# A change to a kernel

A Trainium2 kernel in raw Bass for eight cores. Each change is traced through the code before it is run; then its result is given, and at the end why.

## The inputs

From the reference program:

~~~python
D_MODEL = 2048
BATCH = 4
SEQ = 2048
DEPTH = 2
BRANCH_WIDTH = 1024
N_BRANCH = 3
CONV_A_WIDTH = 3
POOL_WINDOWS = (2, 4, 8, 16)
N_POOL_GROUPS = len(POOL_WINDOWS)
POOL_GROUP_WIDTH = BRANCH_WIDTH // N_POOL_GROUPS
CONV_C_WIDTH = 31
PLE_DIM = 256
RMS_EPS = 1e-6
LN_EPS = 1e-5
N_BRANCH_SLICES = 9
IN_COLS = N_BRANCH_SLICES * BRANCH_WIDTH + N_BRANCH * D_MODEL
kernel_name = "hybrid_conv_pool_conformer_gated_merge"
def setup_inputs(seed: int = 0) -> dict:
    key = jax.random.key(seed)
    ks = jax.random.split(key, 16)
    f32 = jnp.float32
    d, e = D_MODEL, BRANCH_WIDTH
    nrm = lambda k, shape, scale: jax.random.normal(k, shape, f32) * scale
    return {
        "x": nrm(ks[0], (BATCH, SEQ, d), 1.0),
        "p": nrm(ks[1], (DEPTH, BATCH, SEQ, PLE_DIM), 1.0),
        "norm_g": 1.0 + nrm(ks[2], (DEPTH, d), 0.05),
        "w_in": nrm(ks[3], (DEPTH, d, IN_COLS), d ** -0.5),
        "conv_a_w": nrm(ks[4], (DEPTH, CONV_A_WIDTH, e), CONV_A_WIDTH ** -0.5),
        "pool_w": nrm(ks[5], (DEPTH, N_POOL_GROUPS, POOL_GROUP_WIDTH, POOL_GROUP_WIDTH), POOL_GROUP_WIDTH ** -0.5),
        "pool_scale": 1.0 + nrm(ks[6], (DEPTH, e), 0.1),
        "conv_c_w": nrm(ks[7], (DEPTH, CONV_C_WIDTH, e), CONV_C_WIDTH ** -0.5),
        "conv_c_b": nrm(ks[8], (DEPTH, e), 0.02),
        "ln_c_g": 1.0 + nrm(ks[9], (DEPTH, e), 0.05),
        "ln_c_b": nrm(ks[10], (DEPTH, e), 0.02),
        "w_branch_out": nrm(ks[11], (DEPTH, N_BRANCH, e, d), e ** -0.5),
        "w_o": nrm(ks[12], (DEPTH, d, d), d ** -0.5),
        "w_ple_gate": nrm(ks[13], (DEPTH, d, d), d ** -0.5),
        "w_ple_proj": nrm(ks[14], (DEPTH, PLE_DIM, d), PLE_DIM ** -0.5),
        "final_norm_g": 1.0 + nrm(ks[15], (d,), 0.05),
    }
~~~

## The kernel

This version passes the check below. Parts that the changes do not touch are left out, as marked.

~~~python
from contextlib import ExitStack
from collections import deque
import numpy as np
import concourse.bass as bass
import concourse.mybir as mybir
from concourse.bass_utils import run_bass_kernel_spmd
F32 = mybir.dt.float32
BF16 = mybir.dt.bfloat16
AF = mybir.ActivationFunctionType
ALU = mybir.AluOpType
D = 2048
E = 1024
SEQ = 2048
BATCH = 4
DEPTH = 2
PLE = 256
IN_COLS = 15360
HALO = 62
TOK = 1024
TL = TOK + HALO
NCORES = 8
RMS_EPS = 1e-6
LN_EPS = 1e-5
NPAR = 48 + 2 * 304 + 2
C_RMS_EPS = 48 + 2 * 304
ENGS = ("pe", "act", "dve", "pool", "sp")
# ... lines 27 to 44 left out
class Sched:
# ... lines 46 to 49 left out
    def _add_dep(self, op, dep):
# ... lines 51 to 55 left out
        if not dep.is_dma:
            dep.signal = True
    def op(self, eng, meth, kw=None, reads=(), writes=(), dma_sem=None):
        o = Op(eng, meth, kw)
        if dma_sem is not None:
            o.is_dma = True
            o.dsem = dma_sem
            self.dma_counts[dma_sem] = self.dma_counts.get(dma_sem, 0) + 16
            o.dcount = self.dma_counts[dma_sem]
        for r in reads:
            self._add_dep(o, r.writer)
        for w in writes:
            self._add_dep(o, w.writer)
            for rd in w.readers.values():
                self._add_dep(o, rd)
        for w in writes:
            w.writer = o
            w.readers = {}
        for r in reads:
            r.readers[id(o) if o.is_dma else o.eng] = o
        self.ops[eng].append(o)
        return o
# ... lines 78 to 131 left out
        self.lo, self.n, self.nt = lo, n, nt
R_L = [
# ... lines 134 to 137 left out
R_POOL = [Rng(15, 357, 3), Rng(45, 347, 3)]
R_FINAL = Rng(62, 512, 2)
def _par_base(l):
    return 48 + l * 304
def build_program(depth_run=DEPTH):
    nc = bass.Bass("TRN2", target_bir_lowering=False)
    xT = nc.dram_tensor("xT", [D, TL], F32, kind="ExternalInput").ap()
    pT = nc.dram_tensor("pT", [DEPTH, PLE, TL], F32, kind="ExternalInput").ap()
    par_d = nc.dram_tensor("par", [128, NPAR], F32, kind="ExternalInput").ap()
    icnt_d = nc.dram_tensor("icnt", [128, 64], F32, kind="ExternalInput").ap()
    w_in = nc.dram_tensor("w_in", [DEPTH, D, IN_COLS], F32, kind="ExternalInput").ap()
    pool_w = nc.dram_tensor("pool_w", [DEPTH, 4, 256, 256], F32, kind="ExternalInput").ap()
    w_bo = nc.dram_tensor("w_branch_out", [DEPTH, 3, E, D], F32, kind="ExternalInput").ap()
    w_o = nc.dram_tensor("w_o", [DEPTH, D, D], F32, kind="ExternalInput").ap()
    w_pg = nc.dram_tensor("w_ple_gate", [DEPTH, D, D], F32, kind="ExternalInput").ap()
    w_pp = nc.dram_tensor("w_ple_proj", [DEPTH, PLE, D], F32, kind="ExternalInput").ap()
    h_keep = nc.dram_tensor("h_keep", [6 * 128, TL], F32, kind="Internal").ap()
    outT = nc.dram_tensor("outT", [D, TOK], F32, kind="ExternalOutput").ap()
    S = Sched(nc)
    dma_names = ["x0", "x1", "x2", "x3", "x4", "x5", "x6", "x7", "x8", "x9", "x10", "x11", "icnt", "w0", "w1", "w2", "w3", "par", "p", "hw0", "hw1", "hw2", "hw3", "hw4", "hw5", "hr0", "hr1", "hr2", "hr3", "hr4", "hr5", "ring0", "ring1", "side0", "side1", ] + ["late0", "late1", "lates0", "lates1"] + [f"out{i}" for i in range(24)]
    def ACT(out, in_, func, reads, writes, **kw):
        S.op("act", "activation", dict(out=out, in_=in_, func=func, **kw), reads, writes)
    def TT(out, in0, in1, op, reads, writes):
        S.op("dve", "tensor_tensor", dict(out=out, in0=in0, in1=in1, op=op), reads, writes)
    def TS(out, in0, s1, s2, op0, op1, reads, writes):
        kw = dict(out=out, in0=in0, scalar1=s1, scalar2=s2, op0=op0)
        if op1 is not None:
            kw["op1"] = op1
        S.op("dve", "tensor_scalar", kw, reads, writes)
    def STT(out, in0, scalar, in1, op0, op1, reads, writes):
        S.op("dve", "scalar_tensor_tensor", dict(out=out, in0=in0, scalar=scalar, in1=in1, op0=op0, op1=op1), reads, writes)
    def RECIP(out, in_, reads, writes):
        S.op("dve", "reciprocal", dict(out=out, in_=in_), reads, writes)
    def MM(out, lhsT, rhs, start, stop, reads, writes):
        S.op("pe", "matmul", dict(out=out, lhsT=lhsT, rhs=rhs, start=start, stop=stop), reads, writes)
    def DMA(eng, out, in_, reads, writes, sem):
        S.op(eng, "dma_start", dict(out=out, in_=in_), reads, writes, dma_sem=sem)
    with ExitStack() as es:
        ec = es.enter_context
        h = ec(nc.sbuf_tensor("h", [128, 16, TL], F32))
        xn = ec(nc.sbuf_tensor("xn", [128, 16, TL], BF16))
        acc = ec(nc.sbuf_tensor("acc", [128, 16, TL], BF16))
        yb = ec(nc.sbuf_tensor("yb", [128, 8, TL], BF16))
        ring = ec(nc.sbuf_tensor("ring", [128, 2, 16, 256], BF16))
        side = ec(nc.sbuf_tensor("side", [128, 2, 2, 256], BF16))
        pTs = ec(nc.sbuf_tensor("pTs", [128, 2, TL], BF16))
        par = ec(nc.sbuf_tensor("par_s", [128, NPAR], F32))
        icnt = ec(nc.sbuf_tensor("icnt_s", [128, 64], F32))
        ones = ec(nc.sbuf_tensor("ones_s", [128, 128], BF16))
        tmp16 = ec(nc.sbuf_tensor("tmp16", [128, 16], F32))
        Tt = ec(nc.sbuf_tensor("Tt", [128, 6, TL], F32))
        psa = ec(nc.psum_tensor("psa", [128, 8, 512], F32))
        s_pe, s_act, s_dve, s_pool, s_sp = [ec(nc.semaphore(n)) for n in ("s_pe", "s_act", "s_dve", "s_pool", "s_sp")]
        dlist = [ec(nc.semaphore(f"d{i}")) for i in range(len(dma_names))]
        dsems = dict(zip(dma_names, dlist))
        r_bank = [Res(f"bank{i}") for i in range(8)]
        r_h = [[Res(f"h{k}a"), Res(f"h{k}b")] for k in range(16)]
        r_keep = [Res(f"keep{k}") for k in range(6)]
        r_xn = [Res(f"xn{k}") for k in range(16)]
        r_acc = [Res(f"acc{k}") for k in range(16)]
        r_yb = [Res(f"yb{k}") for k in range(8)]
        r_ring = [Res("ring0"), Res("ring1")]
        r_side = [Res("side0"), Res("side1")]
        r_p = Res("p")
        r_par = Res("par")
        r_icnt = Res("icnt")
        r_ones = Res("ones")
        r_tmp16 = Res("tmp16")
        r_Ta = [Res(f"T{i}a") for i in range(6)]
# ... lines 207 to 209 left out
        def bg(n):
            for _ in range(min(n, len(bgq))):
                bgq.popleft()()
        def VH(i):
            k = 12 + i // 2
            v = h[:, k, :].bitcast(BF16)
            return v[:, (i % 2) * TL:(i % 2 + 1) * TL], [r_h[k][i % 2]]
        def TF(i):
            return Tt[:, i, :], [r_Ta[i], r_Tb[i]]
        def TB(i, half):
            v = Tt[:, i, :].bitcast(BF16)
            return v[:, half * TL:(half + 1) * TL], [r_Ta[i] if half == 0 else r_Tb[i]]
        def v3(ap2d, R):
            return ap2d[:, R.lo:TL].rearrange("p (j n) -> p j n", n=R.n)
        class PGrp:
            def __init__(self, base, nt):
                self.base, self.nt = base, nt
                self.res = r_bank[base:base + nt]
        def pv(g, R):
            return psa[:, g.base:g.base + R.nt, 0:R.n]
        def pcol(c):
            return par[:, c:c + 1]
        state = {"pg": 0, "ring": 0, "side": 0, "reserved": set()}
        def next_pg(nt):
            b = state["pg"]
            for _ in range(8):
                if b + nt > 8:
                    b = 0
                if not (set(range(b, b + nt)) & state["reserved"]):
                    break
                b += nt
            assert b + nt <= 8 and not (set(range(b, b + nt)) & state["reserved"])
            state["pg"] = b + nt
            return PGrp(b, nt)
        def load_main(src2d, kch):
            s = state["ring"]
            state["ring"] ^= 1
            DMA("pool", ring[:, s, 0:kch, :], src2d.rearrange("(k p) c -> p k c", p=128), [], [r_ring[s]], f"ring{s}")
            return s
        def load_main512(src2d):
            s = state["ring"]
            state["ring"] ^= 1
            dst = ring[:, s, :, :].rearrange("p (k a) c -> p k (a c)", a=2)
            DMA("pool", dst, src2d.rearrange("(k p) c -> p k c", p=128), [], [r_ring[s]], f"ring{s}")
            return s
        def load_side(src2d):
            s = state["side"]
            state["side"] ^= 1
            DMA("pool", side[:, s, :, :], src2d.rearrange("(k p) c -> p k c", p=128), [], [r_side[s]], f"side{s}")
            return s
        def mm_group(steps, R, at=None):
            g = next_pg(R.nt)
            ns = len(steps)
            for i, (lhsT, rhs2d, shift, reads) in enumerate(steps):
                if at is not None and i in at:
                    at[i]()
                for tt in range(R.nt):
                    lo = R.lo + tt * R.n + shift
                    MM(psa[:, g.base + tt, 0:R.n], lhsT, rhs2d[:, lo:lo + R.n], (i == 0), (i == ns - 1), reads, g.res)
            return g
        def proj_steps(slot, coff, src, r_src):
            return [(ring[:, slot, k, coff:coff + 128], src[:, k, :], 0, [r_ring[slot], r_src[k]]) for k in range(16)]
        r_x = [[Res(f"x{t}_{i4}") for i4 in range(4)] for t in range(3)]
        r_w0 = [Res(f"w0_{i}") for i in range(4)]
        XT = [(t * 362, t * 362 + 362) for t in range(3)]
        stage = [v.rearrange("p a t -> p (a t)").bitcast(F32)[:, 0:4096].rearrange("p (k c) -> p k c", c=256)
                 for v in (yb[:, :, :], xn[:, 8:16, :])]
        def stage_load(s):
            src = w_in[0][:, 7 * E + s * 256: 7 * E + s * 256 + 256].rearrange("(k p) c -> p k c", p=128)
            for i in range(2):
                DMA("sp", stage[s][:, 8 * i:8 * i + 8, :], src[:, 8 * i:8 * i + 8, :], [], [r_w0[2 * s + i]], f"w{2 * s + i}")
        def x_load(t):
            lo, hi = XT[t]
            for i4 in range(4):
                DMA("sp", h[:, 4 * i4:4 * i4 + 4, lo:hi],
                    xT[512 * i4:512 * i4 + 512, lo:hi].rearrange("(k p) t -> p k t", p=128), [], [r_x[t][i4]], f"x{t * 4 + i4}")
        def stage_cast(s, i, eng):
            dst, src = ring[:, s, 8 * i:8 * i + 8, :], stage[s][:, 8 * i:8 * i + 8, :]
            reads = [r_w0[2 * s + i]] + (r_yb if s == 0 else r_xn[8:16])
            if eng == "act":
                ACT(dst, src, AF.Copy, reads, [r_ring[s]])
            else:
                S.op(eng, "tensor_copy", dict(out=dst, in_=src), reads, [r_ring[s]])
        DMA("sp", par[:, :], par_d, [], [r_par], "par")
        stage_load(0)
        x_load(0)
        stage_load(1)
        x_load(1)
        x_load(2)
        DMA("sp", icnt[:, :], icnt_d, [], [r_icnt], "icnt")
        stage_cast(0, 0, "dve")
        stage_cast(0, 1, "act")
        stage_cast(1, 0, "pool")
        stage_cast(1, 1, "pool")
        S.op("dve", "memset", dict(ap=ones[:, :], constant=1.0), [], [r_ones])
        def rms_sq(k, R):
            if k % 2 == 0:
                sq, r_sq = TB(5, (k // 2) % 2)
                ACT(sq[:, R.lo:TL], h[:, k, R.lo:TL], AF.Square, r_h[k], r_sq)
            else:
                sq, r_sq = TB(4, (k // 2) % 2)
                TT(sq[:, R.lo:TL], h[:, k, R.lo:TL], h[:, k, R.lo:TL], ALU.mult, r_h[k], r_sq)
            return sq, r_sq
# ... lines 313 to 327 left out
        def sq_split(R):
            ssum, r_ss = TF(4)
            hi, r_hi = TB(5, 0)
            lo, r_lo = TB(5, 1)
            ACT(hi[:, R.lo:TL], ssum[:, R.lo:TL], AF.Copy, r_ss, r_hi)
            TT(lo[:, R.lo:TL], ssum[:, R.lo:TL], hi[:, R.lo:TL], ALU.subtract, r_ss + r_hi, r_lo)
            return [(hi, r_hi), (lo, r_lo)]
# ... lines 335 to 339 left out
        def rms_stats(R):
# ... lines 341 to 343 left out
            return rms_finish(g, R)
        def norm_col(l, k):
            return pcol(l * 16 + k)
        def first_gates(l, slots):
            rs, r_rs = TF(4)
            r_rst = [Res(f"rs{t}") for t in range(3)]
            r_xgt = [[Res(f"xg{t}_{k}") for k in range(16)] for t in range(3)]
            r_sgt = [Res(f"sg{c}") for c in range(4)]
            sqv = [v[:, 0:1448].rearrange("p (k n) -> p k n", k=4) for v in
                   (Tt[:, 5, :].bitcast(BF16), pTs[:, :, :].rearrange("p a t -> p (a t)"), Tt[:, 3, :].bitcast(BF16))]
            r_sqv = [r_Ta[5], r_p, r_Ta[3]]
            def w(c, k):
                return ring[:, slots[c // 2], k, (c % 2) * 128:(c % 2) * 128 + 128], [r_ring[slots[c // 2]]]
            def gate_mm(c, t, k, bank):
                lo, hi = XT[t]
                lhsT, r_w = w(c, k)
                MM(psa[:, bank, 0:362], lhsT, acc[:, k, lo:hi], (k == 0), (k == 15), r_w + [r_xgt[t][k], r_acc[k]], [r_bank[bank]])
            def gate_raw(c, t, bank):
                lo, hi = XT[t]
                sg, r_sg = TF(c)
                TT(sg[:, lo:hi], psa[:, bank, 0:362], rs[:, lo:hi], ALU.mult, [r_bank[bank], r_rst[t]] + r_rs, r_sg if c == 3 else [r_sgt[c]])
            def gate_sig(c):
                sg, r_sg = TF(c)
                ACT(sg, sg, AF.Sigmoid, [r_sgt[c]] if c < 3 else r_sg, r_sg)
            def xn_part(t, ks):
                lo, hi = XT[t]
                for k in ks:
                    STT(xn[:, k, lo:hi], h[:, k, lo:hi], norm_col(l, k), rs[:, lo:hi], ALU.mult, ALU.mult,
                        [r_x[t][k // 4], r_par, r_rst[t], r_ring[1]] + r_rs + r_h[k], [r_xn[k]] if t == 2 else [])
            for t, (lo, hi) in enumerate(XT):
                base = 3 * (t % 2)
                sb = 6 + t % 2
                for i4 in range(4):
                    q = (t * 4 + i4) % 3
                    ACT(sqv[q], h[:, 4 * i4:4 * i4 + 4, lo:hi], AF.Square,
                        [r_x[t][i4]] + [r for k in range(4 * i4, 4 * i4 + 4) for r in r_h[k]], [r_sqv[q]])
                    for k in range(4 * i4, 4 * i4 + 4):
                        xg, src, reads = acc[:, k, lo:hi], h[:, k, lo:hi], [r_x[t][i4], r_par] + r_h[k]
                        if k % 4 == 3:
                            ACT(xg, src, AF.Copy, reads, [r_xgt[t][k]], scale=norm_col(l, k))
                        else:
                            TS(xg, src, norm_col(l, k), None, ALU.mult, None, reads, [r_xgt[t][k]])
                        for c in range(2):
                            gate_mm(c, t, k, base + c)
                    for k in range(4 * i4, 4 * i4 + 4):
                        MM(psa[:, sb, 0:362], ones[:, :], sqv[q][:, k % 4, :], (k == 0), (k == 15), [r_ones, r_sqv[q]], [r_bank[sb]])
                    if t:
                        xn_part(t - 1, range(4 * i4, 4 * i4 + 4))
                ACT(rs[:, lo:hi], psa[:, sb, 0:362], AF.Ln, [r_bank[sb], r_par], [r_rst[t]], scale=1.0 / D, bias=pcol(C_RMS_EPS))
                ACT(rs[:, lo:hi], rs[:, lo:hi], AF.Exp, [r_rst[t]], [r_rst[t]], scale=-0.5)
                for k in range(16):
                    gate_mm(2, t, k, base + 2)
                for c in range(3):
                    gate_raw(c, t, base + c)
            for t in range(3):
                for k in range(16):
                    gate_mm(3, t, k, 3 + t)
            xn_part(2, range(16))
            for t in range(3):
                gate_raw(3, t, 3 + t)
            for c in range(4):
                gate_sig(c)
            state["pg"] = 0
        def next_gates(l, slots):
            R = R_L[l][0]
            rs, r_rs = TF(5)
            parts = [r_Ta[5], r_Tb[5]]
            bank = [6, 7, 6]
            def stat(t):
                lo = R.lo + t * R.n
                steps = state["sq_steps"]
                for i, (v, r_v) in enumerate(steps):
                    MM(psa[:, bank[t], 0:R.n], ones[:, :], v[:, lo:lo + R.n], (i == 0), (i == len(steps) - 1), [r_ones] + r_v, [r_bank[bank[t]]])
# ... lines 417 to 449 left out
        for l in range(depth_run):
            R_in, R_out = R_L[l]
            PB = _par_base(l)
            wl = w_in[l]
            LO = R_out.lo
            gate_slots = [0, 1] if l == 0 else [load_main(wl[:, 7 * E + j * 256: 7 * E + j * 256 + 256], 16) for j in range(2)]
            (first_gates if l == 0 else next_gates)(l, gate_slots)
            def merge_branch(b):
                for q in range(4):
                    sgs = []
                    for hpair in range(2):
                        d0c = q * 4 + hpair * 2
                        c0 = 9216 + b * 2048 + d0c * 128
                        slot = load_main(wl[:, c0:c0 + 256], 16)
                        for jj in range(2):
                            g = mm_group(proj_steps(slot, jj * 128, xn, r_xn), R_out)
                            sg, r_sg = TF(hpair * 2 + jj)
                            ACT(v3(sg, R_out), pv(g, R_out), AF.Sigmoid, g.res, r_sg)
                            sgs.append((sg, r_sg))
                            bg(3)
                    slot = load_main512(w_bo[l, b][:, q * 512:(q + 1) * 512])
                    wv = ring[:, slot, :, :].rearrange("p (k a) c -> p k (a c)", a=2)
                    for jj in range(4):
                        d = q * 4 + jj
                        steps = [(wv[:, k, jj * 128:(jj + 1) * 128], yb[:, k, :], 0, [r_ring[slot], r_yb[k]]) for k in range(8)]
                        g = mm_group(steps, R_out)
                        sg, r_sg = sgs[jj]
                        if b == 0:
                            TT(v3(acc[:, d, :], R_out), pv(g, R_out), v3(sg, R_out), ALU.mult, g.res + r_sg, [r_acc[d]])
                        else:
                            t, r_t = TF(4 + (jj % 2))
                            TT(v3(t, R_out), pv(g, R_out), v3(sg, R_out), ALU.mult, g.res + r_sg, r_t)
                            TT(acc[:, d, LO:TL], acc[:, d, LO:TL], t[:, LO:TL], ALU.add, [r_acc[d]] + r_t, [r_acc[d]])
                        bg(1)
# ... lines 484 to 494 left out
            for j in range(4):
                u = [2 * j, 2 * j + 1]
                SG = [TF(u[0] % 4), TF(u[1] % 4)]
                if j >= 2:
                    slot = load_main(wl[:, 7 * E + u[0] * 128: 7 * E + u[0] * 128 + 256], 16)
                    for i in range(2):
                        g = mm_group(proj_steps(slot, i * 128, xn, r_xn), R_in)
                        ACT(v3(SG[i][0], R_in), pv(g, R_in), AF.Sigmoid, g.res, SG[i][1])
                        bg(4)
                slot = load_main(wl[:, 6 * E + u[0] * 128: 6 * E + u[0] * 128 + 256], 16)
                for i in range(2):
                    g = mm_group(proj_steps(slot, i * 128, xn, r_xn), R_in)
                    Vi, r_Vi = VH(u[i])
                    TT(v3(Vi, R_in), pv(g, R_in), v3(SG[i][0], R_in), ALU.mult, g.res + SG[i][1], r_Vi)
# ... lines 509 to 511 left out
            for j in range(4):
                u = [2 * j, 2 * j + 1]
                RA = R_CONV3[l]
                tA = [TF(0), TF(1)]
                cv = [TF(2), TF(3)]
                slot = load_main(wl[:, 0 * E + u[0] * 128: 0 * E + u[0] * 128 + 256], 16)
                for i in range(2):
                    g = mm_group(proj_steps(slot, i * 128, xn, r_xn), RA)
                    ACT(v3(tA[i][0], RA), pv(g, RA), AF.Copy, g.res, tA[i][1])
                    bg(3)
                slot = load_main(wl[:, 2 * E + u[0] * 128: 2 * E + u[0] * 128 + 256], 16)
                for i in range(2):
                    g = mm_group(proj_steps(slot, i * 128, xn, r_xn), RA)
                    cx, r_cx = tA[i]
                    co, r_co = cv[i]
# ... lines 527 to 529 left out
                    for sh in (1, 2):
                        STT(co[:, LO:TL], cx[:, LO - sh:TL - sh], pcol(wc + 2 - sh), co[:, LO:TL], ALU.mult, ALU.add,
                            r_cx + r_co + [r_par], r_co)
                    bg(1)
                slot = load_main(wl[:, 1 * E + u[0] * 128: 1 * E + u[0] * 128 + 256], 16)
                for i in range(2):
                    g = mm_group(proj_steps(slot, i * 128, xn, r_xn), R_out)
                    co, r_co = cv[i]
                    TT(v3(co, R_out), pv(g, R_out), v3(co, R_out), ALU.mult, g.res + r_co, r_co)
                    bg(3)
                slot = load_main(wl[:, 3 * E + u[0] * 128: 3 * E + u[0] * 128 + 256], 16)
                for i in range(2):
                    g = mm_group(proj_steps(slot, i * 128, xn, r_xn), R_out)
                    sz, r_sz = tA[i]
                    co, r_co = cv[i]
# ... lines 545 to 548 left out
            for j in range(4):
                u = [2 * j, 2 * j + 1]
                wlen = 2 ** (j + 1)
                RP = R_POOL[l]
                U = [TF(0), TF(1)]
                XY = [TF(2), TF(3)]
                P = [TB(4, 0), TB(4, 1)]
                slot = load_main(wl[:, 4 * E + u[0] * 128: 4 * E + u[0] * 128 + 256], 16)
                for i in range(2):
                    g = mm_group(proj_steps(slot, i * 128, xn, r_xn), RP)
                    Ui, r_Ui = U[i]
                    ACT(v3(Ui, RP), pv(g, RP), AF.Copy, g.res, r_Ui)
# ... lines 561 to 573 left out
                    Pi, r_Pi = P[i]
                    STT(Pi[:, LO:TL], src[:, LO:TL], 1.0 / wlen, Ui[:, LO:TL], ALU.mult, ALU.subtract, r_src + r_Ui, r_Pi)
                    TT(tmp16[:, :], src[:, HALO:HALO + 16], icnt[:, j * 16:(j + 1) * 16], ALU.mult, r_src + [r_icnt], [r_tmp16])
                    TT(Pi[:, HALO:HALO + 16], tmp16[:, :], Ui[:, HALO:HALO + 16], ALU.subtract, [r_tmp16] + r_Ui, r_Pi)
                slot = load_main(wl[:, 5 * E + u[0] * 128: 5 * E + u[0] * 128 + 256], 16)
                for i in range(2):
                    g = mm_group(proj_steps(slot, i * 128, xn, r_xn), R_out)
                    ACT(v3(U[i][0], R_out), pv(g, R_out), AF.Silu, g.res, U[i][1])
                    bg(3)
# ... lines 583 to 589 left out
            def cz_proj(jj, i):
                g = mm_group(proj_steps(cz_slot[jj], i * 128, xn, r_xn), R_out)
                Z, r_Z = TF(i)
                ACT(v3(Z, R_out), pv(g, R_out), AF.Silu, g.res, r_Z)
                return 2 * jj + i, Z, r_Z
            def cz_norm(ui, Z, r_Z):
                a, r_a = TF(2)
                s, r_s = TF(5)
                Vi, r_Vi = VH(ui)
                TT(a[:, LO:TL], Vi[:, LO:TL], mu[:, LO:TL], ALU.subtract, r_Vi + r_mu, r_a)
                TT(a[:, LO:TL], a[:, LO:TL], rstd[:, LO:TL], ALU.mult, r_a + r_rstd, r_a)
                ACT(s[:, LO:TL], a[:, LO:TL], AF.Silu, r_a + [r_par], r_s, bias=pcol(PB + 48 + ui), scale=pcol(PB + 40 + ui))
                TT(yb[:, ui, LO:TL], s[:, LO:TL], Z[:, LO:TL], ALU.mult, r_s + r_Z, [r_yb[ui]])
            bg(len(bgq))
            cz_slot = {0: load_main(wl[:, 8 * E: 8 * E + 256], 16)}
            pre = [cz_proj(0, 0), cz_proj(0, 1)]
            steps = [(ones[:, :], VH(k)[0], 0, [r_ones] + VH(k)[1]) for k in range(8)]
            g1 = mm_group(steps, R_out)
            mu, r_mu = TF(3)
# ... lines 609 to 629 left out
            for o in pre:
                cz_norm(*o)
            for j in range(1, 4):
                cz_slot[j] = load_main(wl[:, 8 * E + 2 * j * 128: 8 * E + 2 * j * 128 + 256], 16)
                for i in range(2):
                    cz_norm(*cz_proj(j, i))
            for k in range(10, 16):
                if l == 0:
                    DMA("sp", h[:, k, :], xT[k * 128:(k + 1) * 128, :], [], r_h[k], f"hr{k - 10}")
                else:
                    DMA("sp", h[:, k, :], h_keep[(k - 10) * 128:(k - 9) * 128, :], [r_keep[k - 10]], r_h[k], f"hr{k - 10}")
            merge_branch(2)
            for q in range(8):
                slot = load_main(w_o[l][:, q * 256:(q + 1) * 256], 16)
                for i in range(2):
                    oc = q * 2 + i
                    g = mm_group(proj_steps(slot, i * 128, acc, r_acc), R_out)
                    TT(v3(h[:, oc, :], R_out), pv(g, R_out), v3(h[:, oc, :], R_out), ALU.add, g.res + r_h[oc], r_h[oc])
                    ACT(xn[:, oc, LO:TL], h[:, oc, LO:TL], AF.Copy, r_h[oc], [r_xn[oc]])
# ... lines 649 to 651 left out
            def load_late(i):
                accf = acc[:, :, :].rearrange("p a t -> p (a t)")
                for base, size, rows, w, held, name in ((2 * TL, 4096, r_acc[2:10], w_pg, late, "late"), (10 * TL, 512, r_acc[10:12], w_pp, late_side, "lates")):
                    ws = accf[:, base + i * size:base + (i + 1) * size].rearrange("p (k c) -> p k c", c=256)
                    r_w = Res(f"{name}{i}")
                    DMA("pool", ws, w[l][:, (6 + i) * 256:(7 + i) * 256].rearrange("(k p) c -> p k c", p=128), [], [r_w] + rows, f"{name}{i}")
                    held.append((ws, r_w))
            for q in range(4 if last else 8):
                if last and q == 3:
                    load_late(0)
                slot = load_main(w_pg[l][:, q * 256:(q + 1) * 256], 16)
                ss = load_side(w_pp[l][:, q * 256:(q + 1) * 256])
                sgs = []
                for i in range(2):
                    g = mm_group(proj_steps(slot, i * 128, xn, r_xn), R_out)
                    sg, r_sg = TF(i)
                    ACT(v3(sg, R_out), pv(g, R_out), AF.Sigmoid, g.res, r_sg)
# ... lines 669 to 691 left out
        l = depth_run - 1
        load_late(1)
        sq_steps = sq_split(R_FINAL)
        t_slots = [(ring[:, load_main(w_pg[l][:, q * 256:(q + 1) * 256], 16), :, :], r_ring[q % 2]) for q in (4, 5)] + late
        t_sides = [(side[:, load_side(w_pp[l][:, q * 256:(q + 1) * 256]), :, :], r_side[q % 2]) for q in (4, 5)] + late_side
        rs = acc[:, 0:2, :].rearrange("p a t -> p (a t)").bitcast(F32)
        tiles = [(HALO, 512), (HALO + 512, 256), (HALO + 768, 256)]
        r_rst = [Res(f"rst{ti}") for ti in range(3)]
        r_sqt = [[Res(f"sqt{ti}_{j}") for j in range(8)] for ti in range(3)]
        def out_stats(ti):
            lo, n = tiles[ti]
            b = next_pg(1).base
# ... lines 704 to 708 left out
        def out_part(ti, k2):
            lo, n = tiles[ti]
            r_o = [Res(f"o{ti}_{k2}_{i}") for i in range(2)]
            for i in range(2):
                k = 2 * k2 + i
                S.op("dve", "scalar_tensor_tensor",
                     dict(out=h[:, k, lo:lo + n], in0=h[:, k, lo:lo + n], scalar=pcol(32 + k), in1=rs[:, lo:lo + n], op0=ALU.mult, op1=ALU.mult),
                     r_h[k] + [r_par, r_rst[ti]], [r_o[i]])
            r_d = Res(f"d{ti}_{k2}")
            r_out.append(r_d)
            DMA("sp", outT[k2 * 256:(k2 + 1) * 256, lo - HALO:lo - HALO + n].rearrange("(k p) t -> p k t", p=128),
                h[:, 2 * k2:2 * k2 + 2, lo:lo + n], r_o, [r_d], f"out{ti * 8 + k2}")
        for ti, (lo, n) in enumerate(tiles):
# ... lines 722 to 754 left out
def _pack_params(norm_g, conv_a_w, pool_scale, conv_c_w, conv_c_b, ln_c_g, ln_c_b, final_norm_g):
    par = np.zeros((128, NPAR), dtype=np.float32)
    for l in range(DEPTH):
        par[:, l * 16:(l + 1) * 16] = norm_g[l].reshape(16, 128).T
        B = _par_base(l)
        par[:, B:B + 24] = conv_a_w[l].reshape(3, 8, 128).transpose(2, 1, 0).reshape(128, 24)
        par[:, B + 24:B + 32] = pool_scale[l].reshape(8, 128).T
        par[:, B + 32:B + 40] = conv_c_b[l].reshape(8, 128).T
        par[:, B + 40:B + 48] = ln_c_g[l].reshape(8, 128).T
        par[:, B + 48:B + 56] = ln_c_b[l].reshape(8, 128).T
        par[:, B + 56:B + 304] = conv_c_w[l].reshape(31, 8, 128).transpose(2, 1, 0).reshape(128, 248)
    par[:, 32:48] = final_norm_g.reshape(16, 128).T
    par[:, C_RMS_EPS] = RMS_EPS
    par[:, C_RMS_EPS + 1] = LN_EPS
    return par
def _icnt_table(half):
    t = np.zeros((128, 64), dtype=np.float32)
    for g, w in enumerate((2, 4, 8, 16)):
        for i in range(16):
            pos = half * TOK + i
            t[:, g * 16 + i] = np.float32(1.0) / np.float32(min(pos + 1, w))
    return t
_NC_CACHE = {}
def kernel(x, p, norm_g, w_in, conv_a_w, pool_w, pool_scale, conv_c_w, conv_c_b,
           ln_c_g, ln_c_b, w_branch_out, w_o, w_ple_gate, w_ple_proj, final_norm_g):
    f = lambda a: np.ascontiguousarray(np.asarray(a, dtype=np.float32))
    x, p = f(x), f(p)
    w_in, pool_w, w_branch_out, w_o, w_ple_gate, w_ple_proj = map(f, (w_in, pool_w, w_branch_out, w_o, w_ple_gate, w_ple_proj))
    par = _pack_params(*map(f, (norm_g, conv_a_w, pool_scale, conv_c_w, conv_c_b, ln_c_g, ln_c_b, final_norm_g)))
    if "nc" not in _NC_CACHE:
        _NC_CACHE["nc"] = build_program()
    nc = _NC_CACHE["nc"]
    in_maps = []
    for c in range(NCORES):
        b, half = c // 2, c % 2
        xT = np.zeros((D, TL), dtype=np.float32)
        pT = np.zeros((DEPTH, PLE, TL), dtype=np.float32)
        g0 = half * TOK - HALO
        s0 = max(g0, 0)
        xT[:, s0 - g0:] = x[b, s0:half * TOK + TOK, :].T
        for l in range(DEPTH):
            pT[l][:, s0 - g0:] = p[l, b, s0:half * TOK + TOK, :].T
        in_maps.append({
            "xT": xT, "pT": pT, "par": par, "icnt": _icnt_table(half),
            "w_in": w_in, "pool_w": pool_w, "w_branch_out": w_branch_out, "w_o": w_o,
            "w_ple_gate": w_ple_gate, "w_ple_proj": w_ple_proj,
        })
    res = run_bass_kernel_spmd(nc, in_maps, core_ids=list(range(NCORES)))
    out = np.empty((BATCH, SEQ, D), dtype=np.float32)
    for c in range(NCORES):
        b, half = c // 2, c % 2
        out[b, half * TOK:(half + 1) * TOK, :] = res.results[c]["outT"].T
    return out
~~~

## The check

Each version is built for the chip and then run in the instruction-level simulator with its race detector on. The run must end, and the outputs must be finite and agree with the reference within bounds. A version can fail by a data race, a semaphore race, a deadlock, NaN or inf, wrong values, a read of memory that it has not written, or a refusal by the build. The simulator fills memory that was never written with NaN and refuses most reads of bytes that still belong to an earlier tile.

## Change 1, to the kernel above

~~~diff
--- before.py
+++ after.py
@@ -145,12 +145,12 @@
     pT = nc.dram_tensor("pT", [DEPTH, PLE, TL], F32, kind="ExternalInput").ap()
     par_d = nc.dram_tensor("par", [128, NPAR], F32, kind="ExternalInput").ap()
     icnt_d = nc.dram_tensor("icnt", [128, 64], F32, kind="ExternalInput").ap()
-    w_in = nc.dram_tensor("w_in", [DEPTH, D, IN_COLS], F32, kind="ExternalInput").ap()
-    pool_w = nc.dram_tensor("pool_w", [DEPTH, 4, 256, 256], F32, kind="ExternalInput").ap()
-    w_bo = nc.dram_tensor("w_branch_out", [DEPTH, 3, E, D], F32, kind="ExternalInput").ap()
-    w_o = nc.dram_tensor("w_o", [DEPTH, D, D], F32, kind="ExternalInput").ap()
-    w_pg = nc.dram_tensor("w_ple_gate", [DEPTH, D, D], F32, kind="ExternalInput").ap()
-    w_pp = nc.dram_tensor("w_ple_proj", [DEPTH, PLE, D], F32, kind="ExternalInput").ap()
+    w_in = nc.dram_tensor("w_in", [DEPTH, IN_COLS // 256, 128, 4096], F32, kind="ExternalInput").ap()
+    pool_w = nc.dram_tensor("pool_w", [DEPTH, 4, 128, 512], F32, kind="ExternalInput").ap()
+    w_bo = nc.dram_tensor("w_branch_out", [DEPTH, 3, 4, 128, 4096], F32, kind="ExternalInput").ap()
+    w_o = nc.dram_tensor("w_o", [DEPTH, 8, 128, 4096], F32, kind="ExternalInput").ap()
+    w_pg = nc.dram_tensor("w_ple_gate", [DEPTH, 8, 128, 4096], F32, kind="ExternalInput").ap()
+    w_pp = nc.dram_tensor("w_ple_proj", [DEPTH, 8, 128, 512], F32, kind="ExternalInput").ap()
     h_keep = nc.dram_tensor("h_keep", [6 * 128, TL], F32, kind="Internal").ap()
     outT = nc.dram_tensor("outT", [D, TOK], F32, kind="ExternalOutput").ap()
     S = Sched(nc)
@@ -244,18 +244,17 @@
         def load_main(src2d, kch):
             s = state["ring"]
             state["ring"] ^= 1
-            DMA("pool", ring[:, s, 0:kch, :], src2d.rearrange("(k p) c -> p k c", p=128), [], [r_ring[s]], f"ring{s}")
+            DMA("pool", ring[:, s, 0:kch, :], src2d.rearrange("p (k c) -> p k c", c=256), [], [r_ring[s]], f"ring{s}")
             return s
         def load_main512(src2d):
             s = state["ring"]
             state["ring"] ^= 1
-            dst = ring[:, s, :, :].rearrange("p (k a) c -> p k (a c)", a=2)
-            DMA("pool", dst, src2d.rearrange("(k p) c -> p k c", p=128), [], [r_ring[s]], f"ring{s}")
+            DMA("pool", ring[:, s, :, :], src2d.rearrange("p (k c) -> p k c", c=256), [], [r_ring[s]], f"ring{s}")
             return s
         def load_side(src2d):
             s = state["side"]
             state["side"] ^= 1
-            DMA("pool", side[:, s, :, :], src2d.rearrange("(k p) c -> p k c", p=128), [], [r_side[s]], f"side{s}")
+            DMA("pool", side[:, s, :, :], src2d.rearrange("p (k c) -> p k c", c=256), [], [r_side[s]], f"side{s}")
             return s
         def mm_group(steps, R, at=None):
             g = next_pg(R.nt)
@@ -275,7 +274,7 @@
         stage = [v.rearrange("p a t -> p (a t)").bitcast(F32)[:, 0:4096].rearrange("p (k c) -> p k c", c=256)
                  for v in (yb[:, :, :], xn[:, 8:16, :])]
         def stage_load(s):
-            src = w_in[0][:, 7 * E + s * 256: 7 * E + s * 256 + 256].rearrange("(k p) c -> p k c", p=128)
+            src = w_in[0][7 * E // 256 + s].rearrange("p (k c) -> p k c", c=256)
             for i in range(2):
                 DMA("sp", stage[s][:, 8 * i:8 * i + 8, :], src[:, 8 * i:8 * i + 8, :], [], [r_w0[2 * s + i]], f"w{2 * s + i}")
         def x_load(t):
@@ -293,14 +292,12 @@
         DMA("sp", par[:, :], par_d, [], [r_par], "par")
         stage_load(0)
         x_load(0)
+        x_load(1)
         stage_load(1)
-        x_load(1)
         x_load(2)
         DMA("sp", icnt[:, :], icnt_d, [], [r_icnt], "icnt")
         stage_cast(0, 0, "dve")
         stage_cast(0, 1, "act")
-        stage_cast(1, 0, "pool")
-        stage_cast(1, 1, "pool")
         S.op("dve", "memset", dict(ap=ones[:, :], constant=1.0), [], [r_ones])
         def rms_sq(k, R):
             if k % 2 == 0:
@@ -350,8 +347,8 @@
             r_xgt = [[Res(f"xg{t}_{k}") for k in range(16)] for t in range(3)]
             r_sgt = [Res(f"sg{c}") for c in range(4)]
             sqv = [v[:, 0:1448].rearrange("p (k n) -> p k n", k=4) for v in
-                   (Tt[:, 5, :].bitcast(BF16), pTs[:, :, :].rearrange("p a t -> p (a t)"), Tt[:, 3, :].bitcast(BF16))]
-            r_sqv = [r_Ta[5], r_p, r_Ta[3]]
+                   (Tt[:, 5, :].bitcast(BF16), pTs[:, :, :].rearrange("p a t -> p (a t)"), yb[:, 0:2, :].rearrange("p a t -> p (a t)"))]
+            r_sqv = [r_Ta[5], r_p, r_yb[0]]
             def w(c, k):
                 return ring[:, slots[c // 2], k, (c % 2) * 128:(c % 2) * 128 + 128], [r_ring[slots[c // 2]]]
             def gate_mm(c, t, k, bank):
@@ -370,37 +367,55 @@
                 for k in ks:
                     STT(xn[:, k, lo:hi], h[:, k, lo:hi], norm_col(l, k), rs[:, lo:hi], ALU.mult, ALU.mult,
                         [r_x[t][k // 4], r_par, r_rst[t], r_ring[1]] + r_rs + r_h[k], [r_xn[k]] if t == 2 else [])
-            for t, (lo, hi) in enumerate(XT):
-                base = 3 * (t % 2)
-                sb = 6 + t % 2
-                for i4 in range(4):
-                    q = (t * 4 + i4) % 3
-                    ACT(sqv[q], h[:, 4 * i4:4 * i4 + 4, lo:hi], AF.Square,
-                        [r_x[t][i4]] + [r for k in range(4 * i4, 4 * i4 + 4) for r in r_h[k]], [r_sqv[q]])
-                    for k in range(4 * i4, 4 * i4 + 4):
-                        xg, src, reads = acc[:, k, lo:hi], h[:, k, lo:hi], [r_x[t][i4], r_par] + r_h[k]
-                        if k % 4 == 3:
-                            ACT(xg, src, AF.Copy, reads, [r_xgt[t][k]], scale=norm_col(l, k))
-                        else:
-                            TS(xg, src, norm_col(l, k), None, ALU.mult, None, reads, [r_xgt[t][k]])
-                        for c in range(2):
-                            gate_mm(c, t, k, base + c)
-                    for k in range(4 * i4, 4 * i4 + 4):
-                        MM(psa[:, sb, 0:362], ones[:, :], sqv[q][:, k % 4, :], (k == 0), (k == 15), [r_ones, r_sqv[q]], [r_bank[sb]])
-                    if t:
-                        xn_part(t - 1, range(4 * i4, 4 * i4 + 4))
+            def piece(t, i4, banks, sb):
+                lo, hi = XT[t]
+                q = (t * 4 + i4) % 3
+                ACT(sqv[q], h[:, 4 * i4:4 * i4 + 4, lo:hi], AF.Square,
+                    [r_x[t][i4]] + [r for k in range(4 * i4, 4 * i4 + 4) for r in r_h[k]], [r_sqv[q]])
+                for k in range(4 * i4, 4 * i4 + 4):
+                    xg, src, reads = acc[:, k, lo:hi], h[:, k, lo:hi], [r_x[t][i4], r_par] + r_h[k]
+                    if k % 2:
+                        ACT(xg, src, AF.Copy, reads, [r_xgt[t][k]], scale=norm_col(l, k))
+                    else:
+                        TS(xg, src, norm_col(l, k), None, ALU.mult, None, reads, [r_xgt[t][k]])
+                    for c in range(2):
+                        gate_mm(c, t, k, banks + c)
+                for k in range(4 * i4, 4 * i4 + 4):
+                    MM(psa[:, sb, 0:362], ones[:, :], sqv[q][:, k % 4, :], (k == 0), (k == 15), [r_ones, r_sqv[q]], [r_bank[sb]])
+            def stat(t, sb):
+                lo, hi = XT[t]
                 ACT(rs[:, lo:hi], psa[:, sb, 0:362], AF.Ln, [r_bank[sb], r_par], [r_rst[t]], scale=1.0 / D, bias=pcol(C_RMS_EPS))
                 ACT(rs[:, lo:hi], rs[:, lo:hi], AF.Exp, [r_rst[t]], [r_rst[t]], scale=-0.5)
-                for k in range(16):
-                    gate_mm(2, t, k, base + 2)
-                for c in range(3):
-                    gate_raw(c, t, base + c)
-            for t in range(3):
-                for k in range(16):
-                    gate_mm(3, t, k, 3 + t)
-            xn_part(2, range(16))
-            for t in range(3):
-                gate_raw(3, t, 3 + t)
+            def late_pair(t, banks):
+                for c in (2, 3):
+                    for k in range(16):
+                        gate_mm(c, t, k, banks + c - 2)
+            for t in range(2):
+                for i4 in range(4):
+                    piece(t, i4, 2 * t, 6 + t)
+                    if t:
+                        xn_part(0, range(4 * i4, 4 * i4 + 4))
+                stat(t, 6 + t)
+                gate_raw(0, t, 2 * t)
+                gate_raw(1, t, 2 * t + 1)
+            stage_cast(1, 0, "pool")
+            stage_cast(1, 1, "pool")
+            late_pair(0, 4)
+            late_pair(1, 0)
+            for i4 in range(4):
+                piece(2, i4, 2, 6)
+                xn_part(1, range(4 * i4, 4 * i4 + 4))
+                if i4 % 2:
+                    for c in (2, 3):
+                        gate_raw(c, i4 // 2, (4, 0)[i4 // 2] + c - 2)
+            stat(2, 6)
+            late_pair(2, 4)
+            gate_raw(0, 2, 2)
+            gate_raw(1, 2, 3)
+            xn_part(2, range(8))
+            gate_raw(2, 2, 4)
+            xn_part(2, range(8, 16))
+            gate_raw(3, 2, 5)
             for c in range(4):
                 gate_sig(c)
             state["pg"] = 0
@@ -452,7 +467,7 @@
             PB = _par_base(l)
             wl = w_in[l]
             LO = R_out.lo
-            gate_slots = [0, 1] if l == 0 else [load_main(wl[:, 7 * E + j * 256: 7 * E + j * 256 + 256], 16) for j in range(2)]
+            gate_slots = [0, 1] if l == 0 else [load_main(wl[(7 * E + j * 256) // 256], 16) for j in range(2)]
             (first_gates if l == 0 else next_gates)(l, gate_slots)
             def merge_branch(b):
                 for q in range(4):
@@ -460,14 +475,14 @@
                     for hpair in range(2):
                         d0c = q * 4 + hpair * 2
                         c0 = 9216 + b * 2048 + d0c * 128
-                        slot = load_main(wl[:, c0:c0 + 256], 16)
+                        slot = load_main(wl[(c0) // 256], 16)
                         for jj in range(2):
                             g = mm_group(proj_steps(slot, jj * 128, xn, r_xn), R_out)
                             sg, r_sg = TF(hpair * 2 + jj)
                             ACT(v3(sg, R_out), pv(g, R_out), AF.Sigmoid, g.res, r_sg)
                             sgs.append((sg, r_sg))
                             bg(3)
-                    slot = load_main512(w_bo[l, b][:, q * 512:(q + 1) * 512])
+                    slot = load_main512(w_bo[l, b, q])
                     wv = ring[:, slot, :, :].rearrange("p (k a) c -> p k (a c)", a=2)
                     for jj in range(4):
                         d = q * 4 + jj
@@ -496,12 +511,12 @@
                 u = [2 * j, 2 * j + 1]
                 SG = [TF(u[0] % 4), TF(u[1] % 4)]
                 if j >= 2:
-                    slot = load_main(wl[:, 7 * E + u[0] * 128: 7 * E + u[0] * 128 + 256], 16)
+                    slot = load_main(wl[(7 * E + u[0] * 128) // 256], 16)
                     for i in range(2):
                         g = mm_group(proj_steps(slot, i * 128, xn, r_xn), R_in)
                         ACT(v3(SG[i][0], R_in), pv(g, R_in), AF.Sigmoid, g.res, SG[i][1])
                         bg(4)
-                slot = load_main(wl[:, 6 * E + u[0] * 128: 6 * E + u[0] * 128 + 256], 16)
+                slot = load_main(wl[(6 * E + u[0] * 128) // 256], 16)
                 for i in range(2):
                     g = mm_group(proj_steps(slot, i * 128, xn, r_xn), R_in)
                     Vi, r_Vi = VH(u[i])
@@ -514,12 +529,12 @@
                 RA = R_CONV3[l]
                 tA = [TF(0), TF(1)]
                 cv = [TF(2), TF(3)]
-                slot = load_main(wl[:, 0 * E + u[0] * 128: 0 * E + u[0] * 128 + 256], 16)
+                slot = load_main(wl[(0 * E + u[0] * 128) // 256], 16)
                 for i in range(2):
                     g = mm_group(proj_steps(slot, i * 128, xn, r_xn), RA)
                     ACT(v3(tA[i][0], RA), pv(g, RA), AF.Copy, g.res, tA[i][1])
                     bg(3)
-                slot = load_main(wl[:, 2 * E + u[0] * 128: 2 * E + u[0] * 128 + 256], 16)
+                slot = load_main(wl[(2 * E + u[0] * 128) // 256], 16)
                 for i in range(2):
                     g = mm_group(proj_steps(slot, i * 128, xn, r_xn), RA)
                     cx, r_cx = tA[i]
@@ -531,13 +546,13 @@
                         STT(co[:, LO:TL], cx[:, LO - sh:TL - sh], pcol(wc + 2 - sh), co[:, LO:TL], ALU.mult, ALU.add,
                             r_cx + r_co + [r_par], r_co)
                     bg(1)
-                slot = load_main(wl[:, 1 * E + u[0] * 128: 1 * E + u[0] * 128 + 256], 16)
+                slot = load_main(wl[(1 * E + u[0] * 128) // 256], 16)
                 for i in range(2):
                     g = mm_group(proj_steps(slot, i * 128, xn, r_xn), R_out)
                     co, r_co = cv[i]
                     TT(v3(co, R_out), pv(g, R_out), v3(co, R_out), ALU.mult, g.res + r_co, r_co)
                     bg(3)
-                slot = load_main(wl[:, 3 * E + u[0] * 128: 3 * E + u[0] * 128 + 256], 16)
+                slot = load_main(wl[(3 * E + u[0] * 128) // 256], 16)
                 for i in range(2):
                     g = mm_group(proj_steps(slot, i * 128, xn, r_xn), R_out)
                     sz, r_sz = tA[i]
@@ -553,7 +568,7 @@
                 U = [TF(0), TF(1)]
                 XY = [TF(2), TF(3)]
                 P = [TB(4, 0), TB(4, 1)]
-                slot = load_main(wl[:, 4 * E + u[0] * 128: 4 * E + u[0] * 128 + 256], 16)
+                slot = load_main(wl[(4 * E + u[0] * 128) // 256], 16)
                 for i in range(2):
                     g = mm_group(proj_steps(slot, i * 128, xn, r_xn), RP)
                     Ui, r_Ui = U[i]
@@ -575,7 +590,7 @@
                     STT(Pi[:, LO:TL], src[:, LO:TL], 1.0 / wlen, Ui[:, LO:TL], ALU.mult, ALU.subtract, r_src + r_Ui, r_Pi)
                     TT(tmp16[:, :], src[:, HALO:HALO + 16], icnt[:, j * 16:(j + 1) * 16], ALU.mult, r_src + [r_icnt], [r_tmp16])
                     TT(Pi[:, HALO:HALO + 16], tmp16[:, :], Ui[:, HALO:HALO + 16], ALU.subtract, [r_tmp16] + r_Ui, r_Pi)
-                slot = load_main(wl[:, 5 * E + u[0] * 128: 5 * E + u[0] * 128 + 256], 16)
+                slot = load_main(wl[(5 * E + u[0] * 128) // 256], 16)
                 for i in range(2):
                     g = mm_group(proj_steps(slot, i * 128, xn, r_xn), R_out)
                     ACT(v3(U[i][0], R_out), pv(g, R_out), AF.Silu, g.res, U[i][1])
@@ -601,7 +616,7 @@
                 ACT(s[:, LO:TL], a[:, LO:TL], AF.Silu, r_a + [r_par], r_s, bias=pcol(PB + 48 + ui), scale=pcol(PB + 40 + ui))
                 TT(yb[:, ui, LO:TL], s[:, LO:TL], Z[:, LO:TL], ALU.mult, r_s + r_Z, [r_yb[ui]])
             bg(len(bgq))
-            cz_slot = {0: load_main(wl[:, 8 * E: 8 * E + 256], 16)}
+            cz_slot = {0: load_main(wl[(8 * E) // 256], 16)}
             pre = [cz_proj(0, 0), cz_proj(0, 1)]
             steps = [(ones[:, :], VH(k)[0], 0, [r_ones] + VH(k)[1]) for k in range(8)]
             g1 = mm_group(steps, R_out)
@@ -630,7 +645,7 @@
             for o in pre:
                 cz_norm(*o)
             for j in range(1, 4):
-                cz_slot[j] = load_main(wl[:, 8 * E + 2 * j * 128: 8 * E + 2 * j * 128 + 256], 16)
+                cz_slot[j] = load_main(wl[(8 * E + 2 * j * 128) // 256], 16)
                 for i in range(2):
                     cz_norm(*cz_proj(j, i))
             for k in range(10, 16):
@@ -640,7 +655,7 @@
                     DMA("sp", h[:, k, :], h_keep[(k - 10) * 128:(k - 9) * 128, :], [r_keep[k - 10]], r_h[k], f"hr{k - 10}")
             merge_branch(2)
             for q in range(8):
-                slot = load_main(w_o[l][:, q * 256:(q + 1) * 256], 16)
+                slot = load_main(w_o[l, q], 16)
                 for i in range(2):
                     oc = q * 2 + i
                     g = mm_group(proj_steps(slot, i * 128, acc, r_acc), R_out)
@@ -654,13 +669,13 @@
                 for base, size, rows, w, held, name in ((2 * TL, 4096, r_acc[2:10], w_pg, late, "late"), (10 * TL, 512, r_acc[10:12], w_pp, late_side, "lates")):
                     ws = accf[:, base + i * size:base + (i + 1) * size].rearrange("p (k c) -> p k c", c=256)
                     r_w = Res(f"{name}{i}")
-                    DMA("pool", ws, w[l][:, (6 + i) * 256:(7 + i) * 256].rearrange("(k p) c -> p k c", p=128), [], [r_w] + rows, f"{name}{i}")
+                    DMA("pool", ws, w[l, 6 + i].rearrange("p (k c) -> p k c", c=256), [], [r_w] + rows, f"{name}{i}")
                     held.append((ws, r_w))
             for q in range(4 if last else 8):
                 if last and q == 3:
                     load_late(0)
-                slot = load_main(w_pg[l][:, q * 256:(q + 1) * 256], 16)
-                ss = load_side(w_pp[l][:, q * 256:(q + 1) * 256])
+                slot = load_main(w_pg[l, q], 16)
+                ss = load_side(w_pp[l, q])
                 sgs = []
                 for i in range(2):
                     g = mm_group(proj_steps(slot, i * 128, xn, r_xn), R_out)
@@ -692,8 +707,12 @@
         l = depth_run - 1
         load_late(1)
         sq_steps = sq_split(R_FINAL)
-        t_slots = [(ring[:, load_main(w_pg[l][:, q * 256:(q + 1) * 256], 16), :, :], r_ring[q % 2]) for q in (4, 5)] + late
-        t_sides = [(side[:, load_side(w_pp[l][:, q * 256:(q + 1) * 256]), :, :], r_side[q % 2]) for q in (4, 5)] + late_side
+        t_slots, t_sides = [], []
+        for q in (4, 5):
+            t_slots.append((ring[:, load_main(w_pg[l, q], 16), :, :], r_ring[q % 2]))
+            t_sides.append((side[:, load_side(w_pp[l, q]), :, :], r_side[q % 2]))
+        t_slots += late
+        t_sides += late_side
         rs = acc[:, 0:2, :].rearrange("p a t -> p (a t)").bitcast(F32)
         tiles = [(HALO, 512), (HALO + 512, 256), (HALO + 768, 256)]
         r_rst = [Res(f"rst{ti}") for ti in range(3)]
@@ -711,9 +730,12 @@
             r_o = [Res(f"o{ti}_{k2}_{i}") for i in range(2)]
             for i in range(2):
                 k = 2 * k2 + i
-                S.op("dve", "scalar_tensor_tensor",
-                     dict(out=h[:, k, lo:lo + n], in0=h[:, k, lo:lo + n], scalar=pcol(32 + k), in1=rs[:, lo:lo + n], op0=ALU.mult, op1=ALU.mult),
-                     r_h[k] + [r_par, r_rst[ti]], [r_o[i]])
+                hk = h[:, k, lo:lo + n]
+                if k % 4 == 1:
+                    ACT(hk, hk, AF.Copy, r_h[k] + [r_par], [r_o[i]], scale=pcol(32 + k))
+                    S.op("pool", "tensor_tensor", dict(out=hk, in0=hk, in1=rs[:, lo:lo + n], op=ALU.mult), [r_rst[ti], r_o[i]], [r_o[i]])
+                else:
+                    STT(hk, hk, pcol(32 + k), rs[:, lo:lo + n], ALU.mult, ALU.mult, r_h[k] + [r_par, r_rst[ti]], [r_o[i]])
             r_d = Res(f"d{ti}_{k2}")
             r_out.append(r_d)
             DMA("sp", outT[k2 * 256:(k2 + 1) * 256, lo - HALO:lo - HALO + n].rearrange("(k p) t -> p k t", p=128),
@@ -774,12 +796,21 @@
             pos = half * TOK + i
             t[:, g * 16 + i] = np.float32(1.0) / np.float32(min(pos + 1, w))
     return t
+def _blocks(w, n):
+    lead, (rows, cols) = w.shape[:-2], w.shape[-2:]
+    m = len(lead)
+    v = w.reshape(lead + (rows // 128, 128, cols // n, n))
+    v = v.transpose(tuple(range(m)) + (m + 2, m + 1, m, m + 3))
+    return np.ascontiguousarray(v.reshape(lead + (cols // n, 128, rows // 128 * n)))
 _NC_CACHE = {}
 def kernel(x, p, norm_g, w_in, conv_a_w, pool_w, pool_scale, conv_c_w, conv_c_b,
            ln_c_g, ln_c_b, w_branch_out, w_o, w_ple_gate, w_ple_proj, final_norm_g):
     f = lambda a: np.ascontiguousarray(np.asarray(a, dtype=np.float32))
     x, p = f(x), f(p)
     w_in, pool_w, w_branch_out, w_o, w_ple_gate, w_ple_proj = map(f, (w_in, pool_w, w_branch_out, w_o, w_ple_gate, w_ple_proj))
+    w_in, pool_w, w_o, w_ple_gate, w_ple_proj = (_blocks(w, 256) for w in (w_in, pool_w, w_o, w_ple_gate, w_ple_proj))
+    w_branch_out = _blocks(w_branch_out, 512)
+    pool_w = pool_w.reshape(DEPTH, 4, 128, 512)
     par = _pack_params(*map(f, (norm_g, conv_a_w, pool_scale, conv_c_w, conv_c_b, ln_c_g, ln_c_b, final_norm_g)))
     if "nc" not in _NC_CACHE:
         _NC_CACHE["nc"] = build_program()
~~~

### Trace

1. Hunks in order.
 - DRAM weights change to blocked shapes: `w_in` is [2, 60, 128, 4096], `w_branch_out` [2, 3, 4, 128, 4096].
 - `load_main`, `load_main512`, `load_side` and `stage_load` take rows of "p (k c)".
 - The SP issue order becomes stage 0, x0, x1, stage 1, x2.
 - The two Pool casts of stage 1 leave the prologue.
 - `sqv[2]` moves from `Tt[:, 3]` to `yb[:, 0:2]`, under `r_yb[0]`.
 - `first_gates` is rewritten with `piece`, `stat` and `late_pair` on banks 0 to 7, and the Pool casts now sit between tile 1 and `late_pair(0, 4)`.
 - All load calls use block indices.
 - `t_slots` and `t_sides` are built alternately.
 - `out_part` sends k % 4 == 1 to ACT and then Pool.
 - The host adds `_blocks`.

2. Does `_blocks` give the order that the loads expect? For `w_in`, m = 1, the reshape is (2, 16, 128, 60, 256), and the transpose (0, 3, 2, 1, 4) gives (2, 60, 128, 16, 256). Element [l, b, p, k*256+c] is the old row k*128+p, column b*256+c. `ring[:, s, k, :]` therefore receives the same data as before. The staged block is 7*1024/256 = 28 plus s, as before.

3. `w_branch_out` uses n = 512: (2, 3, 4, 128, 8*512). The load writes 4096 elements flat per partition as 16 by 256. The reader's view `"p (k a) c -> p k (a c)"` sees k*512 + c, which agrees. `pool_w` becomes (2, 4, 1, 128, 512) and is reshaped to its declared shape. `w_pp` has 2*256 = 512 per row. Branch gates start at 9216/256 = 36, and the last is (9216+2*2048+14*128)/256 = 59, inside 60. Layout closes.

4. Is `sqv[2]` safe in `yb`? Stage 0 occupies the first 4096 fp32 of `yb`, while `sqv[2]` covers 1448 bf16, which is 724 fp32, in chunks k = 0 to 2. The DVE cast (0, 0) reads these chunks with `r_yb` among its reads. The first Square with q = 2 is t = 0, i4 = 2. It writes `r_yb[0]`, so `for rd in w.readers.values()` makes it wait for that cast, and the cast itself waited for DMA w0. The view spills into row 1 without `r_yb[1]`, but any later writer of row 1 consumes projections that PE issues after the statistics matmuls, and the Trainium skill's TensorE page says that matmuls complete in program order. This closes.

5. Banks. t = 0 uses 0, 1 and 6; t = 1 uses 2, 3 and 7. `late_pair(0, 4)` uses 4, 5, and `late_pair(1, 0)` uses 0, 1 after `gate_raw(0, 0, 0)` and `gate_raw(1, 0, 1)` read them. `piece(2, i4, 2, 6)` takes 2, 3, 6 after `gate_raw(0, 1, 2)`, `gate_raw(1, 1, 3)` and `stat(0, 6)`. `late_pair(2, 4)` follows the reads of 4, 5 issued at i4 = 1. Each matmul names its bank in writes, so each reuse waits for the reader. No bank holds two open groups. This closes.

6. Who reads stage 1, and who may overwrite it? `stage[1]` is still `xn[:, 8:16, :]` flattened and viewed as fp32. DMAs w2 and w3 write it under `r_w0[2]` and `r_w0[3]`, with no dependence on any xn resource. The Pool casts read it and write `r_ring[1]`. The only guard on an early xn write is the read of `r_ring[1]` in `xn_part`, because its write list is `[r_xn[k]] if t == 2 else []`.

7. Does that guard still work for tile 0? `xn_part(0, range(4 * i4, 4 * i4 + 4))` runs in the loop `for t in range(2)` at t = 1. At i4 = 2 it records STTs for k = 8 to 11, and at i4 = 3 for k = 12 to 15. `stage_cast(1, 0, "pool")` is recorded only after this loop. `S.op` adds a read dependency on `r.writer` as it stands at that moment. No operation has written `r_ring[1]` by then: the prologue contains only the stage 0 casts, into `r_ring[0]`. The guard names no operation.

8. What do those STTs touch? For k = 8 the output is `xn[:, 8, 0:362]`, bytes 0 to 723 of the stage area, which are fp32 columns 0 to 180 of chunk 0 in stage 1. For k = 12 the output begins at bf16 offset 4*1086 = 4344 of 8192, fp32 offset 2172, in chunk 8, which w3 writes. Their waits are `r_x[0][k // 4]`, `r_par`, `r_rst[0]`, rs and `r_h[k]`. None names w2 or w3.

9. Could another wait order w2 before the STT? DVE may wait for x1 pieces through the `TS` of tile 1. SP issues x1 before w2, so x1's completion does not imply that w2 was even issued. The first wait on w2 belongs to the Pool cast. The write by DMA w2 and the DVE write to `xn[:, 8, 0:362]` are therefore unordered.

10. What happens at the cast? It writes `r_ring[1]`, whose readers include the latest DVE STT from `xn_part(0)`. It therefore waits for the overwriting instructions to finish. If w2 landed first, the cast converts bf16 activation pairs as fp32 weights for gate columns 256 and up, and c = 2, 3 become wrong. If w2 landed last, `xn` tile 0 holds raw weight bytes. Either order damages values, but the missing order is already a fault.

11. Is `xn_part(1)` affected too? It is recorded after both casts, so `r_ring[1].writer` is the second Pool cast. That is enough for its rows only if the first cast is finished as well. Both casts write `r_ring[1]`, so `S.op` makes the second wait for the first. No new fault is needed here.

12. The tail: ACT scales `hk` in place with no `r_rst[ti]` wait, where the removed STT had one. Its ordering against the statistics reads depends on `out_stats`, whose lines are left out, so nothing is concluded. Pool's `tensor_tensor` uses SBUF fp32 operands, and `[r_rst[ti], r_o[i]]` orders it after ACT. The DMA reads both `r_o`. The alternated `t_slots` loads keep slots 0, 1 for q = 4, 5, given even toggles.

13. Ranking: the fault of steps 7 to 9 comes in the first layer, on every schedule, since no semaphore path joins DMAs w2, w3 to the tile 0 `xn` writes. With the race detector on, the forecast is a data race on `xn[:, 8:16]`, ahead of the wrong gate values that would follow.

Verdict before the run: it fails with a data race (chance of passing: 4 in 100).

### Result

The version failed with a data race.

~~~text
RaceCondition: Single-core race (core 0)
WRITE(xn) without proper synchronization with prior op WRITE(xn) that updates d15 to 16, but this WRITE only waited on d15 >= 0. The prior op is SDMA packets on HWDGE queue of SP (qSPDynamicHW) engines 0,1,2,3,4,5,6,7,8,9,10,11,12,13,14,15 (#11 on engine 0).
Prior Instruction I-18413 :  SP DMACopy out=[dt.float32@xn_set+4344:[[8688, 128], [1, 2048]]] in=[dt.float32@w_in_set+15204352:[[4096, 128], [1, 2048]]] queue=qSPDynamicHW mode=Copy oob_is_err=True cce_op=AluOpType.bypass single_packet=False ant_dge_precooked=True  update:S[d15]+=16
Current Instruction I-16367 : DVE TensorScalarPtr out=[dt.bfloat16@xn_set+8688:[[17376, 128], [1, 362]]] in=[dt.float32@h_set+8688:[[17376, 128], [1, 362]], dt.float32@par_s_set+8:[[658, 128], [1, 1]], dt.float32@Tt_set+4344:[[6516, 128], [1, 362]]] op0=AluOpType.mult reverse0=False op1=AluOpType.mult reverse1=False apply_transpose=False is_tensor_scalar_addr=False is_scalar_tensor_tensor=True is_tensor_tensor_scan=False negate_second_output=False 
~~~

## Trying a fix

Steps 6 to 9 found this. `d15` is w2: its DMA fills `xn` from fp32 offset 4344, and the DVE write at bf16 offset 8688 is k = 8, tile 0, the same byte. Tile 0's `xn_part` must be recorded after both Pool casts, which also keeps tile 1's pieces free of stage 1.

~~~diff
--- before.py
+++ after.py
@@ -394,6 +394,4 @@
                 for i4 in range(4):
                     piece(t, i4, 2 * t, 6 + t)
-                    if t:
-                        xn_part(0, range(4 * i4, 4 * i4 + 4))
                 stat(t, 6 + t)
                 gate_raw(0, t, 2 * t)
@@ -401,4 +399,5 @@
             stage_cast(1, 0, "pool")
             stage_cast(1, 1, "pool")
+            xn_part(0, range(16))
             late_pair(0, 4)
             late_pair(1, 0)
~~~

Every tile 0 write to `xn` now finds the second Pool cast as the writer of `r_ring[1]`, and the casts wait for w2 and w3, as the passing kernel's guard did. The casts need nothing from DVE, so no cycle arises, and no bank or buffer moves. The remaining risk is a second fault hidden until now, above all the ACT scaling in `out_part`, which dropped its wait on `r_rst[ti]` and rests on left-out lines. Chance of passing: 80 in 100.

The patched version passed the check.

The run confirms that the guard closes the reported race and that no other fault shows under the check; the patched version was not run on a chip. The patch cures the fault. It gives up the interleaving of tile 0's `xn_part` with tile 1's pieces. "must be recorded after both Pool casts" is too strong for the whole of tile 0's `xn_part`: only k = 8 to 15 write bytes of stage 1, so the calls for k = 0 to 7 could have stayed in the loop. Recording both casts before the tile loop would also put them ahead of every tile 0 write and restore the guard. The doubt about `out_part` rested on left-out lines.

## Why change 1 failed

The deciding rule comes from the code: `S.op` takes `r.writer` as it stands when the call is recorded, so a read of a resource never waits for a writer recorded later; that writer waits for the read instead. Before the change both Pool casts were recorded ahead of `first_gates`, and the read of `r_ring[1]` found the second one. A chip would be harmed (not run): the cast waits for the overwriting STTs, so either the staged weights or `xn` are lost.

The trace in hindsight. The forecast was right. Step 7 decided it, with step 8 placing the overlap and step 9 excluding an indirect order through x1. The result confirms the w2 pair with k = 8. The w3 overlap for k = 12 is not named, but follows from the same missing wait. Step 12's even toggles rested on left-out lines, and its ACT scaling doubt rested on `out_stats`, also left out. The failing run settled neither. The patched version keeps `out_part` and the alternated loads as the change wrote them and passed, so the check found no fault in either.

To carry over. When a recorded operation moves later in a scheduler that takes a resource's last writer at recording time, check every earlier-recorded access that relied on it as a guard, above all for scratch data aliased onto a buffer under other resource names.
